# A change to a kernel

A Trainium2 kernel in raw Bass. Each change is traced through the code before it is run; then its result is given, and at the end why.

## The inputs

From the reference program:

~~~python
D_MODEL = 1024
BATCH = 1
SEQ = 512
DEPTH = 2
DEC_BATCH = 8
DEC_SEQ = 16
PAST_LEN = 256
CHUNK = 64
N_A_LAYERS = DEPTH // 2
N_B_LAYERS = DEPTH - N_A_LAYERS
MLSTM_INNER = 2 * D_MODEL
MLSTM_HEADS = 4
MLSTM_HEAD_DIM = MLSTM_INNER // MLSTM_HEADS
QKV_BLOCK = 4
CONV_WIDTH = 4
MLA_HEADS = 8
QK_NOPE_DIM = 128
QK_ROPE_DIM = 64
V_HEAD_DIM = 128
KV_LORA_RANK = 256
Q_LORA_RANK = 384
MLA_GATE_WIDTH = MLA_HEADS * V_HEAD_DIM
MLA_SCALE = 1.0 / math.sqrt(QK_NOPE_DIM + QK_ROPE_DIM)
ROPE_BASE = 10000.0
Q_BLOCK = 128
EPS = 1e-6
kernel_name = "yoco_mlstm_mla_stream_step"
~~~

The reference program's inputs, by name, type and shape:

~~~text
x_prompt: float32 [1, 512, 1024]
x_sample: float32 [8, 16, 1024]
state_mlstm_C: float32 [1, 8, 4, 512, 512]
state_mlstm_n: float32 [1, 8, 4, 512]
state_mlstm_m: float32 [1, 8, 4]
state_mlstm_conv: float32 [1, 8, 3, 2048]
cache_mla_ckv: float32 [8, 256, 256]
cache_mla_kpe: float32 [8, 256, 64]
a_norm_w: float32 [1, 1024]
a_w_in: float32 [1, 1024, 4096]
a_conv_w: float32 [1, 4, 2048]
a_conv_b: float32 [1, 2048]
a_w_q: float32 [1, 512, 4, 4]
a_w_k: float32 [1, 512, 4, 4]
a_w_v: float32 [1, 512, 4, 4]
a_w_gates: float32 [1, 6144, 8]
a_b_gates: float32 [1, 8]
a_outnorm_w: float32 [1, 2048]
a_skip: float32 [1, 2048]
a_w_out: float32 [1, 2048, 1024]
kv_norm_w: float32 [1024]
kv_w_dkv: float32 [1024, 320]
kv_latent_norm_w: float32 [256]
kv_w_uk: float32 [256, 8, 128]
kv_w_uv: float32 [256, 8, 128]
b_norm_w: float32 [1, 1024]
b_w_in: float32 [1, 1024, 1408]
b_q_norm_w: float32 [1, 384]
b_w_uq: float32 [1, 384, 1536]
b_w_out: float32 [1, 1024, 1024]
final_norm_w: float32 [1024]
~~~

## The kernel

This version passes the check below. Parts that the changes do not touch are left out, as marked.

~~~python
import math
from contextlib import ExitStack
import concourse.bass as bass
from concourse import mybir
F32 = mybir.dt.float32
BF16 = mybir.dt.bfloat16
ACT = mybir.ActivationFunctionType
ALU = mybir.AluOpType
AX_X = mybir.AxisListType.X
P = 128
SEQ, STREAMS, STEP, PAST = 512, 8, 16, 256
T = SEQ + STREAMS * STEP
TT = T // P
NP = SEQ // P
HALF = T // 2
D = 1024
KD = D // P
INNER = 2 * D
NI = INNER // P
HEADS, HD = 4, 512
KH = HD // P
TAPS = 4
HIST = TAPS - 1
PROMPT_X = HIST + SEQ
X_END = HIST + T
# ... lines 26 to 33 left out
KSCALE = float(HD) ** -0.5
ASCALE = float(128 + ROPE) ** -0.5
FAR = -1e30
# ... lines 37 to 43 stand in the diff
V_CB = V_CONV + NI * TAPS
V_ON = V_CB + NI
# ... lines 46 to 56 left out
R_ONEH = R_RESET + T
R_N = R_ONEH + HEADS
ARENA = 36976
# ... lines 60 to 65 left out
class Tally:
    def __init__(self, sem, step):
        self.sem, self.step, self.base, self.k, self.j, self.per = sem, step, 0, 0, None, 0
# ... lines 69 to 72 left out
class Counts:
    def __init__(self, eng):
        self.eng, self.of = eng, {}
    def tally(self, sem, step=1):
# ... lines 77 to 80 left out
    def up(self, sem, step=1):
        self.tally(sem, step).k += 1
        return step
    def skip(self, sem, n=1, step=1):
        self.tally(sem, step).k += n
    def all(self, sem, ahead=0, step=1):
        t = self.tally(sem, step)
        v = t.value(ahead)
        return v if t.j is not None or v > 0 else None
    def next(self, sem, step=1):
        v = self.all(sem, 1, step)
        self.skip(sem, 1, step)
        return v
    def rounds(self, times, body, first=0):
# ... lines 95 to 99 left out
        with self.eng.Fori(first + 1, first + times) as j:
# ... lines 101 to 103 left out
            for t in self.of.values():
                assert t.k == t.per, (t.sem, t.k, t.per)
        for t in self.of.values():
            t.base, t.k, t.j = t.base + times * t.per, 0, None
def program(nc, i, o):
    with ExitStack() as ctx:
        def sem(name):
            return ctx.enter_context(nc.semaphore(name))
        def pb(name, cols):
            return ctx.enter_context(nc.psum_tensor(name, [P, cols], F32))
        v_dram = nc.dram_tensor("v_scratch", [HEADS, TT, P, HD], F32, kind="Internal").ap()
        k_dram = nc.dram_tensor("k_scratch", [NI, P, T], F32, kind="Internal").ap()
# ... lines 116 to 118 left out
        bank = [pb(f"bank_{n}", 512) for n in range(4)]
        small = work[1][:, 512:1024]
# ... lines 121 to 127 stand in the diff
        def two(ap):
            return ap.rearrange("p (a b) -> p a b", a=2)
        def sb(name, shape, dt=F32):
            return ctx.enter_context(nc.sbuf_tensor(name, shape, dt))
        ident = sb("ident", [P, P])
# ... lines 133 to 137 left out
        xc = sb("xc", [P, NI, T])
# ... lines 139 to 144 left out
        arena = sb("arena", [P, ARENA])
        wq_rep = xc[:, NI - 1, 0:NI * 16].rearrange("p (a b c) -> p a b c", b=4, c=4)
        wqk = xc[:, NI - 1, NI * 16:2 * NI * 16].rearrange("p (a b c) -> p a b c", b=4, c=4)
        top, area = [0], [arena[:, :]]
# ... lines 149 to 156 left out
        def take(*dims):
            return shaped(cut(math.prod(dims)), dims)
        def take16(*dims):
            return shaped(cut(math.prod(dims) // 2).bitcast(BF16), dims)
        class Buffers:
            def __init__(self, stage, fill, free, bfill, bfree):
                def raised(what, which):
                    return {n: sem(f"{stage}_{what}_{n}") for n in which}
                self.fill, self.free = raised("work_filled", fill), raised("work_emptied", free)
                self.bfill, self.bfree = raised("bank_filled", bfill), raised("bank_emptied", bfree)
        A = Buffers("A", (0, 1), (0, 1), (), ())
# ... lines 168 to 170 left out
        Dd.fill, Dd.free = C.fill, C.free
        E = Buffers("E", (0, 1), (0, 1), range(4), range(4))
        F = Buffers("F", (0, 1), (0, 1), (), ())
# ... lines 174 to 180 stand in the diff
            prob_ready qb_ready tok_ready y_out dve_own act_own pool_own
            x1_in basis_ready rope_swapped vec_in base_in squares_summed masks_ready gate_mm gate_out gate_ready
# ... lines 183 to 189 stand in the diff
         x1_in, basis_ready, rope_swapped, vec_in, base_in, squares_summed, masks_ready, gate_mm, gate_out, gate_ready,
         out_squared, out_summed, out_root, own_kept, sample_out, sample_norm, sample_weighed, ys_out1,
         bc_mm, bc_out, m_rows, key_turned, kz_ready, kn_ready, q_ready, part_ready, part_added, exp_ready, score_mm, score_out, small_mm, small_out, upd_mm, upd_done,
# ... lines 193 to 200 stand in the diff
        c_in = [sem(f"c_in{n}") for n in range(CS)]
        c_out = [sem(f"c_out{n}") for n in range(CS)]
        block = ctx.enter_context(nc.Block())
        c_at = ARENA - CS * 4 * HD
        top[0] = c_at
# ... lines 206 to 208 left out
        top[0] = c_at
# ... lines 210 to 212 left out
        top[0] = 0
        w_mix.append(take(4, KH, P))
        top[0] = 0
# ... lines 216 to 218 left out
        hist = take(NI, STREAMS, HIST)
        wv_c = take(NI, 4)
# ... lines 221 to 231 stand in the diff
        assert a_end <= c_at - 3688, a_end
        top[0] = c_at
        ct = [take(4, HD) for _ in range(CS)]
        top[0] = 0
        vh = take(NP, HD)
# ... lines 237 to 250 stand in the diff
        wpar = take(2, P)
        hn = [take(HD) for _ in range(2)]
        cps = [take(HD) for _ in range(2)]
        kwsum = take(KH, P)
        ptsum = take(SEQ)
        gate_rows = ptsum[:, 0:HALF]
        q_new = ptsum.rearrange("p (a b) -> p a b", a=KH)
        st6, mv = take(TT, 6), take(TT, 2)
        tiny = take(TT, 8)
        den_s = take(16)
        nq = take(2)
        nqm = take(STREAMS)
        assert top[0] <= c_at - 3688, top[0]
        top[0] = c_at - 3688
        assert top[0] >= a_end, (top[0], a_end)
# ... lines 266 to 277 stand in the diff
        wi_col = take(HEADS)
# ... lines 279 to 285 left out
        later = take(2, P)
# ... lines 287 to 294 stand in the diff
        top[0] = 0
# ... lines 296 to 316 left out
        top[0] = k0
# ... lines 318 to 320 left out
        top[0] = q0
# ... lines 322 to 339 left out
        top[0] = 0
# ... lines 341 to 349 left out
        top[0] = 0
# ... lines 351 to 359 left out
        top[0] = 0
# ... lines 361 to 379 left out
        def leave(c):
# ... lines 381 to 388 stand in the diff
        KEY_TILES, QUERY_TILE = {KH: (0, 1), 2 * KH: (2, 3)}, 3 * KH
        MACS = KH * (KH - 1)
        def k_adds(n):
            head, i = divmod(n, KH)
# ... lines 393 to 398 stand in the diff
            return [NP, *range(NP)]
        def turn_bank(h, n):
            return (later_turns if h else first_turns)[n]
        def score_bank(h, t):
            banks = pair_bank if h else pair_bank + [bank[2], bank[3], stream_h]
# ... lines 404 to 409 left out
        def own_tiles(ap):
            return ap.rearrange("p (b t) -> p b t", t=STEP)
        def x_streams(s, tap, n=STEP):
            return xin[s][:, X_END:XPW].rearrange("p (b w) -> p b w", w=HIST + STEP)[:, :, tap:tap + n]
        @block.sync
        def _(sp):
# ... lines 416 to 429 left out
            for dst, name in [(hist, "hist"), (wq_c[:], "wq"), (gqk, "gqk"), (ident[:], "ident"), (gate_w[:, 0], "gate_v")]:
# ... lines 431 to 433 left out
            for dst, name in ((rowc[0:HEADS], "rows"), (n_t, "n0"), (bmask, "bmask"), (parity, "parity"), (later, "later"), (wq_rep, "wq_rep")):
                sp.dma_start(dst, i[name]).then_inc(misc_in, c.up(misc_in, 16))
            def load_weight(n, s, user):
# ... lines 437 to 446 stand in the diff
                if last == KH - 1:
# ... lines 448 to 454 stand in the diff
                sp.dma_start(ct[s % CS], i["c0"][s]).then_inc(c_in[s % CS], 16)
            for s in range(CS):
# ... lines 457 to 472 stand in the diff
                sp.wait_ge(pc_out, KH * h + q + 1)
                sp.dma_start(o["p_c"][h * KH + q], cps[q % 2]).then_inc(cp_out[q % 2], 16)
            sp.wait_ge(exp_rows, 1)
            sp.dma_start(m_dram[:, 0:T], m_row[0:HEADS]).then_inc(m_rows, 16)
            sp.dma_start(m_dram[:, T:T + P], wi_row[0:HEADS]).then_inc(m_rows, 16)
            def load_m(h):
                sp.wait_ge(m_rows, 16 * (h + 1))
                sp.wait_ge(exp_ready, TT * h)
                sp.wait_ge(qm_ready, h)
                sp.dma_start(mbw, m_dram[h:h + 1, :].to_broadcast([P, T + P])).then_inc(m_rows, 16)
            def stage_b(h):
                for n in range(STEPS):
# ... lines 485 to 496 left out
                    sp.wait_ge(upd_done, 4 * (s + 1))
# ... lines 498 to 584 left out
        def _(pe):
# ... lines 586 to 609 left out
            last.then_inc(A.fill[0], c.up(A.fill[0]))
# ... lines 611 to 618 left out
            def stage_a(n):
                s, last_x = n % 2, n == NI - 1
# ... lines 621 to 639 left out
                if not last_x and n:
                    last_products(n + 1, 1 - s)
# ... lines 642 to 661 stand in the diff
                            last = mm(bank[3][32 * r:32 * r + 32, 0:HALF], gate_w[:, q, h * KH + i, :],
                                      tiles[:, i, a * HALF:(a + 1) * HALF], start=h == 0 and q == 0 and k == 0,
                                      stop=h == HEADS - 1 and q == 1 and k == KH - 2, skip_group_check=True, tile_position=(0, 32 * r))
                last.then_inc(v_turned, 1)
            def plain_z(s):
                pe.wait_ge(w_in[2 * s + 1], c.next(w_in[2 * s + 1], step=16))
                if (due := c.all(A.free[1])) is not None:
                    pe.wait_ge(A.free[1], due)
# ... lines 670 to 673 left out
                last.then_inc(A.fill[1], c.up(A.fill[1]))
                c.skip(A.free[1])
            def plain_x(s):
                pe.wait_ge(A.free[0], c.all(A.free[0]))
# ... lines 678 to 680 left out
                last.then_inc(A.fill[0], c.up(A.fill[0]))
# ... lines 682 to 688 left out
            def first_product(n, s):
                pe.wait_ge(w_in[2 * s], c.next(w_in[2 * s], step=16))
                if isinstance(n, int) and n == 2:
                    pe.wait_ge(basis_x_ready, 2)
                    pe.wait_ge(A.free[0], c.all(A.free[0]))
# ... lines 694 to 696 left out
            def middle_products(n, s):
# ... lines 698 to 703 left out
                pe.wait_ge(A.free[1], c.all(A.free[1]))
# ... lines 705 to 709 left out
            def last_products(n, s):
                pe.wait_ge(prod_kept, c.next(prod_kept))
                product(0, ring[:, 2 * s, lower, :], xh[:, lower, 0:HALF], False, prod_mm)
                pe.wait_ge(prod_sum, c.all(prod_sum, ahead=1))
                product(1, w_mix[s][:, 3], xh[:, lower, HALF:T], True, A.fill[0])
                c.skip(A.free[0])
            def fourth_product(n, s, sums=3):
                pe.wait_ge(w_in[2 * s + 1], c.next(w_in[2 * s + 1], step=16))
                pe.wait_ge(prod_sum, c.all(prod_sum, ahead=sums))
# ... lines 719 to 729 left out
            for q in (1, 0):
                for a in range(2):
                    last = mm(bank[2 * q + a][0:HEADS, 0:HALF], gsel[:, a, q, :], gate_rows, start=True, stop=True)
                last.then_inc(G.fill[q], c.up(G.fill[q]))
            def turn_keys(h, tiles):
# ... lines 735 to 749 stand in the diff
            def broadcast_first_m():
                pe.wait_ge(sel_ready, 1)
# ... lines 752 to 766 left out
            def scores(h, t):
                if t == 0:
                    pe.wait_ge(part_added, keys_added(h))
                    pe.wait_ge(q_ready, h + 1)
                    if h:
                        pe.wait_ge(small_out, 2 * h)
                if h and t >= 2:
                    pe.wait_ge(score_out, TT * h + t - 1)
                q0 = t * P
                for q in range(KH):
                    last = mm(score_bank(h, t), k_t[:, q, q0:q0 + P], xc[:, h * KH + q, q0:q0 + WID[t]],
                              start=q == 0, stop=q == KH - 1)
                    if q == KH - 1:
                        last.then_inc(score_mm, 1)
                    if t == 0:
                        old_sum(h, q)
            def small_sums(h):
                if h == 0:
                    pe.wait_ge(bc_out, 1)
                    pe.wait_ge(G.bfree[0], c.all(G.bfree[0], ahead=1))
                    pe.wait_ge(cols_ready, 4)
                pe.wait_ge(score_out, TT * h + 1)
                key_sum(0)
                for t in range(1, NP):
                    pe.wait_ge(weights_summed, (NP - 1) * h + t)
# ... lines 792 to 800 stand in the diff
                    pe.wait_ge(kn_ready, 1)
                scores(0, t)
            turn_keys(0, range(3, TT))
            broadcast_first_m()
            pe.wait_ge(exp_rows, c.all(exp_rows, ahead=2))
            for q, row in enumerate((a_row, em_row, wu_row)):
# ... lines 807 to 812 left out
            pe.wait_ge(sel_ready, 2)
# ... lines 814 to 1067 left out
            def stage_e(p):
# ... lines 1069 to 1095 left out
                def scores(t):
                    n = (t + 1) * P
                    if t == 0:
                        pe.wait_ge(rotated, c.next(rotated))
                        if p == 0:
                            pe.wait_ge(tok_ready, c.next(tok_ready))
                    for a in range(2):
                        if (due := c.all(E.bfree[a])) is not None:
                            pe.wait_ge(E.bfree[a], due)
                        mm(bank[a][:, 0:n], qn[a][:, t * P:(t + 1) * P], kn[a][:, 0:n], start=True, stop=False)
                    for a in range(2):
                        rows = slice(a * ROPE, (a + 1) * ROPE)
                        op = mm(bank[a][:, 0:n], qpe[rows, t * P:(t + 1) * P], kpe[rows, 0:n], start=False, stop=True,
                                tile_position=(a * ROPE, 0))
                        op.then_inc(E.bfill[a], c.up(E.bfill[a]))
                        c.skip(E.bfree[a])
# ... lines 1112 to 1248 left out
        def _(act):
# ... lines 1250 to 1257 left out
            for a in range(2):
                op = nc.scalar.activation(rstd[:, a * HALF:(a + 1) * HALF], bank[a][:, 0:HALF], ACT.Sqrt,
                                          bias=eps_t[:], scale=1.0 / D)
                op.then_inc(root if a else act_own, c.up(root if a else act_own))
# ... lines 1262 to 1264 left out
            def weigh(dst, src, scale, parts):
# ... lines 1266 to 1271 left out
                nc.scalar.activation(dst, src, ACT.Copy, scale=scale).then_inc(part_ready, c.up(part_ready))
# ... lines 1273 to 1277 left out
            def stage_a(n):
                s, last_x = n % 2, n == NI - 1
                if (due := c.all(tail_kept, ahead=-1)) is not None:
                    act.wait_ge(tail_kept, due)
                nc.scalar.activation(x_streams(s, 0, HIST), hist[:, n], ACT.Copy).then_inc(act_own, c.up(act_own))
                act.wait_ge(A.free[0], c.next(A.free[0]))
                op = nc.scalar.activation(x_streams(s, HIST), own_tiles(xst[s]), ACT.Copy)
                op.then_inc(act_own, c.up(act_own))
# ... lines 1286 to 1294 stand in the diff
                    act.wait_ge(A.free[1], c.next(A.free[1]))
                    nc.scalar.activation(zs[s], zs[s], ACT.Silu).then_inc(zs_ready, c.up(zs_ready))
                if not last_x:
                    gate_z()
                if n and not last_x:
# ... lines 1300 to 1311 stand in the diff
                    act.wait_ge(basis_ready, 1)
                for out in range(KH):
                    weigh(None if i else k_acc[:, out, :], xc[:, n, :], wk_s[:, n, out:out + 1], part_a)
                if n in KEY_TILES:
                    act.wait_ge(basis_ready, 2)
# ... lines 1317 to 1327 stand in the diff
            leave(c)
            R = slice(0, HEADS)
            act.wait_ge(misc_in, c.next(misc_in, step=16))
            act.wait_ge(misc_in, c.all(misc_in, ahead=5, step=16))
            act.wait_ge(G.fill[1], c.next(G.fill[1]))
            for part, src in ((slice(0, HALF), bank[2][R, 0:HALF]), (slice(HALF, T), bank[3][R, 0:HALF])):
                op = nc.scalar.activation(fx[R, part], src, ACT.Identity, bias=rowc[R, R_BF:R_BF + 1])
                op.then_inc(act_own, c.up(act_own))
            act.wait_ge(act_own, c.all(act_own))
            nc.scalar.activation(t_row[R], fx[R], ACT.Abs).then_inc(act_own, c.up(act_own))
            act.wait_ge(act_own, c.all(act_own))
            nc.scalar.activation(t_row[R], t_row[R], ACT.Exp, scale=-1.0).then_inc(act_own, c.up(act_own))
            act.wait_ge(act_own, c.all(act_own))
            nc.scalar.activation(t_row[R], t_row[R], ACT.Ln, bias=ones_f[R, 0:1]).then_inc(softplus, c.up(softplus))
            def keep_key(h, m):
                act.wait_ge(key_turned, TT * h + m + 1)
# ... lines 1344 to 1346 left out
                if raised is kn_ready:
                    nc.scalar.activation(kh[:, :, t, :], src, ACT.Copy).then_inc(raised, 1)
                else:
                    nc.scalar.activation(kh[:, :, t, :], src, ACT.Copy, scale=cols[:, 2, t, h:h + 1]).then_inc(raised, 1)
            for m in range(3):
                keep_key(0, m)
            act.wait_ge(exp_args, c.next(exp_args))
            nc.scalar.activation(wi_row[R], wi_row[R], ACT.Exp).then_inc(exp_rows, c.up(exp_rows))
            act.wait_ge(exp_args, c.next(exp_args))
            nc.scalar.activation(dec_row[R], dec_row[R], ACT.Exp).then_inc(act_own, c.up(act_own))
            act.wait_ge(exp_args, c.next(exp_args))
            nc.scalar.activation(wu_row[R], wu_row[R], ACT.Exp).then_inc(act_own, c.up(act_own))
            act.wait_ge(exp_args, c.next(exp_args))
# ... lines 1360 to 1399 left out
            def turned(h, t):
# ... lines 1401 to 1403 left out
                for q in range(KH):
                    raised = turn_out if q == KH - 1 else act_own
                    on = V_ON + h * KH + q
                    op = nc.scalar.activation(h_t[:, q, t * P:(t + 1) * P], bank[0][:, q * P:(q + 1) * P], ACT.Copy,
                                              scale=vec[:, on:on + 1])
                    op.then_inc(raised, c.up(raised))
            def keep_c(h, q):
# ... lines 1411 to 1413 left out
                nc.scalar.activation(cps[q % 2], pair_bank[q % 2], ACT.Copy).then_inc(pc_out, 1)
# ... lines 1415 to 1418 left out
            assert adds[0] == KEYS_A
            def next_keys(h, out):
                if h + 1 < HEADS:
                    if out == 0:
# ... lines 1423 to 1428 stand in the diff
                normalise(h, 1)
                turned(h, 0)
# ... lines 1431 to 1438 stand in the diff
                turned(h, 3)
                next_keys(h, 2)
                keep_c(h, 2)
                next_keys(h, 3)
# ... lines 1443 to 1458 left out
            for m in range(1, OUT_PAIRS):
                act.wait_ge(prod_mm, out_product(m, FIRST))
                nc.scalar.activation(o1_kept, quarter[0], ACT.Copy).then_inc(prod_kept, c.up(prod_kept))
# ... lines 1462 to 1476 left out
            def root_of(out, width, summed=G.bfill[3]):
                act.wait_ge(summed, c.next(summed))
                for a in range(2):
                    op = nc.scalar.activation(out[:, a * HALF:(a + 1) * HALF], bank[a][:, 0:HALF], ACT.Sqrt,
                                              bias=eps_t[:], scale=1.0 / width)
# ... lines 1482 to 1595 left out
        def _(dve):
# ... lines 1597 to 1633 left out
            def slot_free(s):
                if (due := c.all(tail_kept, ahead=-1)) is not None:
                    dve.wait_ge(tail_kept, due)
            def stored(s):
                if (due := c.all(z_out[s], step=16)) is not None:
                    dve.wait_ge(z_out[s], due)
                c.skip(z_out[s], step=16)
            def plain_x(s):
                slot_free(s)
                dve.wait_ge(A.fill[0], c.next(A.fill[0]))
                op = v.tensor_tensor(two(xin[s][:, HIST:X_END]), halves(work[0]), two(rstd[:]), ALU.mult)
                op.then_inc(A.free[0], c.up(A.free[0]))
            def plain_z(s):
                dve.wait_ge(A.fill[1], c.next(A.fill[1]))
                stored(s)
                op = v.tensor_tensor(two(zs[s]), halves(work[1]), two(rstd[:]), ALU.mult)
                op.then_inc(A.free[1], c.up(A.free[1]))
            def finish_x(s):
                dve.wait_ge(A.fill[0], c.next(A.fill[0]))
                dve.wait_ge(prod_sum, c.all(prod_sum))
                op = v.tensor_tensor(xin[s][:, HIST + HALF:X_END], quarter[1], u4, ALU.add)
                op.then_inc(A.free[0], c.up(A.free[0]))
            def finish_z(s):
                dve.wait_ge(A.fill[1], c.next(A.fill[1]))
                op = v.tensor_tensor(zs[s][:, 0:HALF], quarter[3], u2, ALU.add)
                op.then_inc(A.free[1], c.up(A.free[1]))
            def middle_sums(n, s):
                c.skip(prod_mm)
# ... lines 1662 to 1668 stand in the diff
            def lower_right(s):
                dve.wait_ge(prod_mm, c.next(prod_mm))
                dve.wait_ge(prod_sum, c.all(prod_sum))
                stored(s)
                v.tensor_tensor(zs[s][:, HALF:T], quarter[3], u4, ALU.add).then_inc(prod_sum, c.up(prod_sum))
            def upper_left(s):
                slot_free(s)
                dve.wait_ge(prod_mm, c.next(prod_mm))
                v.tensor_copy(xin[s][:, HIST:HIST + HALF], quarter[0]).then_inc(prod_sum, c.up(prod_sum))
            def normalised_x():
                for k in range(KD):
                    raised = basis_x_ready if k == KD - 1 else dve_own
                    op = v.tensor_tensor(xh[:, k, :], xn[:, k, :], rstd[:], ALU.mult)
                    op.then_inc(raised, c.up(raised))
            def mixed_x():
                dve.wait_ge(basis_x_ready, c.all(basis_x_ready))
                left, right = slice(0, HALF), slice(HALF, T)
                op = v.tensor_tensor(x_mix[:, 0], xh[:, 0:KH, right], xh[:, 0:KH, left], ALU.subtract)
                op.then_inc(basis_x_ready, c.up(basis_x_ready))
                dve.wait_ge(basis_x_ready, c.all(basis_x_ready))
# ... lines 1689 to 1705 stand in the diff
                if n < 2:
# ... lines 1707 to 1710 left out
                else:
# ... lines 1712 to 1730 stand in the diff
                    op = v.scalar_tensor_tensor(a1, x_streams(s, tap), w, a1, ALU.mult, ALU.add)
                    op.then_inc(raised, c.up(raised))
                    if tap < TAPS - 1:
                        dve.wait_ge(dve_own, c.all(dve_own))
# ... lines 1735 to 1746 stand in the diff
                        lower_right(1 - s)
# ... lines 1748 to 1751 left out
            R = slice(0, HEADS)
# ... lines 1753 to 1756 left out
            dve.wait_ge(misc_in, c.next(misc_in, step=16))
            dve.wait_ge(misc_in, c.all(misc_in, ahead=5, step=16))
            dve.wait_ge(v_turned, (TT + 1) * HEADS)
            v.tensor_copy(gate_rows, bank[3][:, 0:HALF]).then_inc(gates_read, 1)
# ... lines 1761 to 1763 left out
            for a in range(2):
                part, raised = slice(a * HALF, (a + 1) * HALF), gates_read if a else dve_own
                op = v.tensor_scalar(a_row[R, part], bank[a][R, 0:HALF], rowc[R, R_BI:R_BI + 1], None, ALU.add)
                op.then_inc(raised, 1 if a else c.up(raised))
            dve.wait_ge(softplus, c.next(softplus))
# ... lines 1769 to 1864 left out
            def statistics(h, t):
                src = pair_bank[t % 2] if t < NP else stream_h
                own, den = tiny[:, t], den_s[:, S_DEN + t:S_DEN + t + 1]
                dve.wait_ge(pv_mm, TT * h + t + 1)
                v.bn_stats(st6[:, t], src).then_inc(dve_own, c.up(dve_own))
                if t == NP:
                    v.tensor_tensor(nqm, den_s[:, S_NQ:S_NQ + STREAMS], wq_mask[:, h], ALU.mult).then_inc(dve_own, c.up(dve_own))
                    dve.wait_ge(dve_own, c.all(dve_own))
                    v.reduce_sum(nq[:, 0:1], nqm, AX_X).then_inc(dve_own, c.up(dve_own))
                    dve.wait_ge(dve_own, c.all(dve_own))
                    v.tensor_tensor(nq[:, 1:2], nq[:, 0:1], den, ALU.add).then_inc(dve_own, c.up(dve_own))
                    dve.wait_ge(dve_own, c.all(dve_own))
                    den = nq[:, 1:2]
                v.scalar_tensor_tensor(own[:, 1:2], den, -1.0, den, ALU.mult, ALU.max).then_inc(dve_own, c.up(dve_own))
                dve.wait_ge(dve_own, c.all(dve_own))
                v.bn_aggr(mv[:, t], st6[:, t]).then_inc(dve_own, c.up(dve_own))
                v.tensor_tensor(own[:, 1:2], own[:, 1:2], cols[:, 1, t, h:h + 1], ALU.max).then_inc(dve_own, c.up(dve_own))
                dve.wait_ge(dve_own, c.all(dve_own))
                v.reciprocal(own[:, 2:3], own[:, 1:2]).then_inc(dve_own, c.up(dve_own))
                dve.wait_ge(dve_own, c.all(dve_own))
                op = v.tensor_scalar(own[:, 4:5], mv[:, t, 1:2], own[:, 2:3], None, ALU.mult)
                op.then_inc(dve_own, c.up(dve_own))
                dve.wait_ge(dve_own, c.all(dve_own))
                op = v.tensor_scalar(own[:, 3:4], own[:, 4:5], own[:, 2:3], EPS, ALU.mult, ALU.add)
                op.then_inc(var_ready, 1)
            def update(h, n):
                s, par = STEPS * h + n, n // KH
                for g in range(4):
# ... lines 1893 to 1896 left out
                    op.then_inc(upd_done, 1)
# ... lines 1898 to 1907 left out
            def add_skip(h, part, tile):
                dve.wait_ge(turn_out, TT * h + tile + 1)
                for q in range(KH):
                    n = h * KH + q
                    raised = y_added if q == KH - 1 else dve_own
                    v.scalar_tensor_tensor(h_t[:, q, part], xc[:, n, part], vec[:, V_SK + n:V_SK + n + 1],
                                           h_t[:, q, part], ALU.mult, ALU.add).then_inc(raised, c.up(raised))
# ... lines 1915 to 1925 left out
            for h in range(HEADS):
                keep_sums(h)
                statistics(h, 0)
# ... lines 1929 to 1938 stand in the diff
                update(h, 5)
                add_skip(h, slice(0, SEQ), NP - 1)
# ... lines 1941 to 1955 left out
            for s in range(CS):
                dve.wait_ge(c_out[s], 16 * HEADS * STEPS // CS)
# ... lines 1958 to 2181 left out
        def _(pool):
# ... lines 2183 to 2293 left out
            def inverse_root(h, t):
                own = tiny[:, t]
                pool.wait_ge(var_ready, TT * h + t + 1)
                g.tensor_tensor(own[:, 4:5], own[:, 3:4], half_neg, ALU.pow).then_inc(pool_own, c.up(pool_own))
                pool.wait_ge(pool_own, c.all(pool_own))
                g.tensor_tensor(own[:, 5:6], own[:, 4:5], own[:, 2:3], ALU.mult).then_inc(pool_own, c.up(pool_own))
                pool.wait_ge(pool_own, c.all(pool_own))
                op = g.tensor_scalar(own[:, 6:7], mv[:, t, 0:1], own[:, 5:6], -1.0, ALU.mult, ALU.mult)
                op.then_inc(pow_ready, 1)
            def add_k(h, t):
                if t == 1:
                    pool.wait_ge(kw_ready, KH * (h + 1))
                    first = kh[:, :, 0, :]
                else:
                    pool.wait_ge(pool_own, c.all(pool_own))
                    first = kwsum
                raised = kwsum_ready if t == NP - 1 else pool_own
                g.tensor_tensor(kwsum, first, kh[:, :, t, :], ALU.add).then_inc(raised, c.up(raised))
# ... lines 2312 to 2319 left out
            def sum_weights(h):
                if h:
                    pool.wait_ge(small_mm, 2 * h)
                for s in range(1, NP):
# ... lines 2324 to 2327 left out
                    op = g.tensor_tensor(ptsum[:, s * P:SEQ], first[:, s * P:SEQ], pt[:, OFF[s]:OFF[s] + WID[s]], ALU.add)
                    op.then_inc(weights_summed, 1)
            for h in range(HEADS):
                more = h + 1 < HEADS
                sum_weights(h)
                inverse_root(h, 0)
                if more:
                    new_queries(h + 1, (0, 1), q_new)
# ... lines 2336 to 2348 stand in the diff
                gated(h, slice(0, SEQ), 1)
                inverse_root(h, NP)
            gated(HEADS - 1, slice(SEQ, T), 2)
            c.skip(squares, KD)
            c.skip(squares_summed)
            pool.wait_ge(misc_in, 16 * 9)
# ... lines 2355 to 2417 left out
            def mix_gate_weights(p):
                w0, w1 = ring[:, 2 * p % SLOTS], ring[:, (2 * p + 1) % SLOTS]
# ... lines 2420 to 2505 left out
    after = token[:, None] > token[None, :]
# ... lines 2507 to 2576 left out
~~~

## The check

Each version is built for the chip and then run in the instruction-level simulator with its race detector on. The run must end, and the outputs must be finite and agree with the reference within bounds. A version can fail by a data race, a semaphore race, a deadlock, NaN or inf, wrong values, a read of memory that it has not written, or a refusal by the build. The simulator fills memory that was never written with NaN and refuses most reads of bytes that still belong to an earlier tile.

## Change 1, to the kernel above

~~~diff
--- before.py
+++ after.py
@@ -37,7 +37,6 @@
 OWN = PAST + STEP
 KEYS_W = 3 * OWN + 4 * P
 SLOTS = 4
-VS = 3
 CS = 4
 STEPS = 2 * KH
 V_CONV = 0
@@ -121,7 +120,8 @@
         stream_h = work[1][:, 0:512]
         pair_bank = [work[0][:, 0:512], work[0][:, 512:1024]]
         first_turns = [stream_h, bank[1], bank[0], bank[1], bank[0]]
-        later_turns = [pair_bank[0], pair_bank[1], bank[0], bank[1], bank[2]]
+        later_turns = [pair_bank[0], bank[0], bank[1], bank[2], pair_bank[1]]
+        acc_p, v_part = bank[0], [bank[1][:, 0:HALF], bank[2][:, 0:HALF]]
         quarter = [work[0][:, 0:HALF], work[0][:, 512:512 + HALF], work[1][:, 0:HALF], work[1][:, 512:512 + HALF]]
         def halves(buf):
             return buf[:, :].rearrange("p (a b) -> p a b", a=2)[:, :, 0:HALF]
@@ -174,7 +174,7 @@
         O = Buffers("O", (0, 1), (0, 1), (), ())
         H = Buffers("H", (0,), (), (), ())
         names = """const_in ones_ready squares root normed tap0 conv_done xc_ready gates_read tail_kept
-            vs_ready v_done v_turned zs_ready stage_left softplus exp_args exp_rows sel_ready cols_ready misc_in
+            vs_ready v_done v_mixed v_turned zs_ready stage_left softplus exp_args exp_rows sel_ready cols_ready misc_in
             hk_in hv_in hz_in qm_ready kw_ready kwsum_ready
             dmax_ready var_ready pow_ready y_ready out_done pair_in latents_ready rotated
             pair_done max_ready
@@ -183,7 +183,7 @@
             out_squared out_summed out_root own_kept sample_out sample_norm sample_weighed ys_out1
             bc_mm bc_out m_rows key_turned kz_ready kn_ready q_ready part_ready part_added exp_ready score_mm score_out small_mm small_out upd_mm upd_done pv_mm norm_done turn_mm turn_out pc_mm pc_out y_added weights_summed prod_mm prod_kept prod_sum y_mixed pool_mixed basis_x_ready """.split()
         (const_in, ones_ready, squares, root, normed, tap0, conv_done, xc_ready, gates_read, tail_kept,
-         vs_ready, v_done, v_turned, zs_ready, stage_left, softplus, exp_args, exp_rows, sel_ready, cols_ready, misc_in,
+         vs_ready, v_done, v_mixed, v_turned, zs_ready, stage_left, softplus, exp_args, exp_rows, sel_ready, cols_ready, misc_in,
          hk_in, hv_in, hz_in, qm_ready, kw_ready, kwsum_ready,
          dmax_ready, var_ready, pow_ready, y_ready, out_done, pair_in, latents_ready, rotated, pair_done, max_ready,
          prob_ready, qb_ready, tok_ready, y_out, dve_own, act_own, pool_own,
@@ -193,8 +193,7 @@
          pv_mm, norm_done, turn_mm, turn_out, pc_mm, pc_out, y_added, weights_summed, prod_mm, prod_kept, prod_sum, y_mixed, pool_mixed, basis_x_ready) = (sem(n) for n in names)
         x_in = [sem(f"x_in{n}") for n in range(4)]
         w_in = [sem(f"weights_in{n}") for n in range(SLOTS)]
-        v_out = [sem(f"v_out{n}") for n in range(VS)]
-        k_out = sem("k_out")
+        v_out, k_out = sem("v_out"), sem("k_out")
         z_out, cp_out = ([sem(f"{n}{s}") for s in range(2)] for n in ("z_out", "prompt_c_out"))
         keys_in = [sem(f"keys_in{n}") for n in range(3)]
         out_w_in = sem("out_weights_in")
@@ -221,11 +220,11 @@
         gate_w = take(2, NI, GP)
         xin = [take(XPW) for _ in range(2)]
         xst = [x[:, HIST + SEQ:X_END] for x in xin]
-        acc = [take(T) for _ in range(2)]
+        acc_s = [take(P) for _ in range(2)]
         zs = [take(T) for _ in range(2)]
         v_acc = take(KH, T)
         k_acc = take(KH, T)
-        v_tok = [take(HD) for _ in range(VS)]
+        v_tok = [take(HD) for _ in range(TT)]
         part_a = [take(T) for _ in range(4)]
         q_part = rstd[:, 0:KH * P].rearrange("p (a b) -> p a b", a=KH)
         a_end = top[0]
@@ -237,14 +236,14 @@
         assert top[0] == KH * KH * P
         k_t = take(KH, T)
         q_t = take(KH, P)
+        kc = take(KH, T)
         kh = take(KH, TT, P)
         v_s = [take(HD) for _ in range(2)]
         kz_at = top[0]
         kz = [take(2, KH, P) for _ in range(2)]
         zh = take(KH, T)
-        kc = take(KH, T)
+        h_t = take(KH, T)
         h_at = top[0]
-        h_t = take(KH, T)
         pt = take(DW)
         qm = take(KH, 2, P)
         mbw = take(T + P)
@@ -266,12 +265,12 @@
         half_neg = take(1)
         row_at = top[0]
         rowc = take(R_N)
-        part_b = [arena[:, row_at + n * T:row_at + (n + 1) * T] for n in range(2)]
-        assert 2 * T <= R_N
+        part_b = [arena[:, row_at + n * T:row_at + (n + 1) * T] for n in range(4)]
         m_row = take(T)
         wi_row = take(P)
         msel = take(T)
         wisel = take(P)
+        assert row_at + len(part_b) * T <= top[0]
         decsel = shaped(kwsum[:, 0, 0:HEADS * STREAMS], (HEADS, STREAMS))
         decb = take(HEADS, STREAMS)
         cols = take(3, TT, HEADS)
@@ -287,8 +286,7 @@
         m_out = take(1 + STREAMS)
         dec_row = take(STREAMS)
         assert top[0] <= c_at, top[0]
-        top[0] = h_at
-        fx = take(T)
+        fx = h_t[:, 0, :]
         top[0] = kz_at
         lf, b_row, a_row, a2, wu_row, em_row, t_row = (take(T) for _ in range(7))
         assert top[0] <= h_at
@@ -381,8 +379,7 @@
             c.eng.drain().then_inc(stage_left, 1)
             c.eng.wait_ge(stage_left, 4)
         def scratch_written(eng):
-            for n, written in enumerate(v_out):
-                eng.wait_ge(written, 16 * len(range(n, HEADS * TT, len(v_out))))
+            eng.wait_ge(v_out, 16 * HEADS * TT)
             eng.wait_ge(k_out, 16 * HEADS)
             for written in z_out:
                 eng.wait_ge(written, 16 * (NI // 2))
@@ -393,6 +390,11 @@
             firsts = sum((KH - 1) * len(outs) for tile, outs in KEY_TILES.items() if tile < n)
             return MACS * head + KH * i + firsts
         KEYS_A = k_adds(NI - 1)
+        def v_added(n, out, a=1):
+            head, i = divmod(n, KH)
+            return 2 * KH * ((KH - 1) * head + i - 1) + 2 * out + a + 1
+        def values_added(n):
+            return v_added(n, KH - 1) if n % KH else v_added(n - 1, KH - 1) if n else 0
         def keys_added(h):
             return KEYS_A + MACS * h if h else k_adds(3 * KH - 1)
         def turn_order(h):
@@ -437,10 +439,20 @@
                 if user is not None:
                     sp.wait_ge(user, c.next(user))
                 sp.dma_start(ring[:, s], i["stream"][n]).then_inc(w_in[s], c.up(w_in[s], 16))
+            def chunks(dram, h, part):
+                return dram[h * KH:(h + 1) * KH, :, part].rearrange("c p n -> p c n")
+            def load_k(h):
+                if h:
+                    sp.wait_ge(key_turned, TT * h)
+                else:
+                    sp.wait_ge(k_out, 16)
+                sp.dma_start(kc, chunks(k_dram, h, slice(0, T))).then_inc(hk_in, 16)
             for n in range(NI):
                 s = n % 2
                 for r in range(2):
                     load_weight(2 * n + SLOTS + r, 2 * s + r, A.fill[r])
+                if n == NI - 1:
+                    load_k(0)
                 sp.wait_ge(zs_ready, n + 1)
                 sp.dma_start(z_dram[n], zs[s]).then_inc(z_out[s], c.up(z_out[s], 16))
                 head, last = divmod(n, KH)
@@ -448,7 +460,7 @@
                     for t in range(TT):
                         m = TT * head + t
                         sp.wait_ge(vs_ready, m + 1)
-                        sp.dma_start(v_dram[head, t], v_tok[m % len(v_tok)]).then_inc(v_out[m % len(v_tok)], 16)
+                        sp.dma_start(v_dram[head, t], v_tok[t]).then_inc(v_out, 16)
                     sp.wait_ge(part_added, k_adds(n))
                     sp.dma_start(k_dram[head * KH:(head + 1) * KH].rearrange("c p n -> p c n"), k_acc).then_inc(k_out, 16)
             def load_c(s):
@@ -457,16 +469,9 @@
                 load_c(s)
             sp.wait_ge(stage_left, 4)
             scratch_written(sp)
-            def chunks(dram, h, part):
-                return dram[h * KH:(h + 1) * KH, :, part].rearrange("c p n -> p c n")
-            def load_k(h):
-                if h:
-                    sp.wait_ge(key_turned, TT * h)
-                sp.dma_start(kc, chunks(k_dram, h, slice(0, T))).then_inc(hk_in, 16)
             def load_v(h):
                 sp.dma_start(vh, v_dram[h, 0:NP].rearrange("t p n -> p t n")).then_inc(hv_in, 16)
                 sp.dma_start(v_s[h % 2], v_dram[h, NP]).then_inc(hv_in, 16)
-            load_k(0)
             load_v(0)
             sp.dma_start(o["conv"], tails[:]).then_inc(out_done, c.up(out_done, 16))
             def store_prompt_c(h, q):
@@ -642,20 +647,20 @@
             def turn_values(h):
                 if h == 0:
                     pe.wait_ge(const_in, 16 * 5)
-                pe.wait_ge(v_done, NI // HEADS * (h + 1))
+                pe.wait_ge(v_done, values_added(KH * h + KH - 1))
                 for t in range(TT):
                     m = TT * h + t
-                    if m >= 3:
+                    if t == 0:
+                        pe.wait_ge(xc_ready, KH * (h + 1))
+                    if t >= 3:
                         pe.wait_ge(vs_ready, m - 2)
                     for o in range(KH):
-                        last = nc.tensor.transpose(bank[m % 3][:, o * P:(o + 1) * P], v_acc[:, o, t * P:(t + 1) * P], ident[:])
+                        last = nc.tensor.transpose(bank[t % 3][:, o * P:(o + 1) * P], v_acc[:, o, t * P:(t + 1) * P], ident[:])
                     last.then_inc(v_turned, 1)
             def gates(h):
                 if h == 0:
                     pe.wait_ge(basis_ready, 1)
                 for q, tiles in enumerate((v_acc, xc[:, h * KH:(h + 1) * KH])):
-                    if q:
-                        pe.wait_ge(xc_ready, KH * (h + 1))
                     for k in range(0, KH, 2):
                         for r in range(4):
                             i, a = k + r // 2, r % 2
@@ -735,15 +740,17 @@
                 if tiles[0] == 0:
                     pe.wait_ge(hk_in, 16 * (h + 1))
                     if h:
-                        pe.wait_ge(pc_out, KH * h)
+                        pe.wait_ge(pc_out, KH * h - 1)
                     else:
                         pe.wait_ge(gates_read, 2)
                 for m in tiles:
                     t = turn_order(h)[m]
                     if h == 0 and m >= 3:
                         pe.wait_ge(kn_ready, m - 1)
-                    if h and m >= 2:
-                        pe.wait_ge(upd_done, 4 * (STEPS * h - 1) - 5 + m)
+                    if h and m == NP:
+                        pe.wait_ge(pc_out, KH * h)
+                    elif h and m:
+                        pe.wait_ge(upd_done, 4 * (STEPS * h - 1) - 4 + m)
                     for q in range(KH):
                         last = nc.tensor.transpose(turn_bank(h, m)[:, q * P:(q + 1) * P], kc[:, q, t * P:(t + 1) * P], ident[:])
                     last.then_inc(key_turned, 1)
@@ -792,9 +799,9 @@
                     key_sum(t)
                 pe.wait_ge(score_out, TT * (h + 1))
                 key_sum(NP).then_inc(small_mm, 1)
-            for t in range(2):
-                scores(0, t)
+            scores(0, 0)
             turn_keys(0, range(3))
+            scores(0, 1)
             pe.wait_ge(softplus, 1)
             for t in range(2, TT):
                 if t == NP:
@@ -1286,9 +1293,9 @@
                 act.wait_ge(act_own, c.all(act_own))
                 w0 = vec[:, n * TAPS + V_CONV:n * TAPS + V_CONV + 1]
                 b0 = vec[:, n + V_CB:n + V_CB + 1]
-                op = nc.scalar.activation(acc[s][:, 0:SEQ], xin[s][:, 0:SEQ], ACT.Identity, scale=w0, bias=b0)
+                op = nc.scalar.activation(acc_p[:, :], xin[s][:, 0:SEQ], ACT.Identity, scale=w0, bias=b0)
                 op.then_inc(act_own, c.up(act_own))
-                op = nc.scalar.activation(own_tiles(acc[s][:, SEQ:T]), x_streams(s, 0), ACT.Identity,
+                op = nc.scalar.activation(own_tiles(acc_s[s]), x_streams(s, 0), ACT.Identity,
                                           scale=w0, bias=b0)
                 op.then_inc(tap0, c.up(tap0))
                 def gate_z():
@@ -1300,12 +1307,33 @@
                     act.wait_ge(prod_mm, c.next(prod_mm))
                     nc.scalar.activation(p1_kept, quarter[0], ACT.Copy).then_inc(prod_kept, c.up(prod_kept))
                     c.skip(prod_mm, 4)
+                head, i = divmod(n, KH)
+                def weigh_values(outs):
+                    if i == 0 and head and outs[0] == 0:
+                        act.wait_ge(v_turned, (TT + 1) * head)
+                    for out in outs:
+                        w = wv_c[:, n, out:out + 1]
+                        if i == 0:
+                            op = nc.scalar.activation(v_acc[:, out, :], xin[s][:, HIST:X_END], ACT.Copy, scale=w)
+                            op.then_inc(v_mixed, c.up(v_mixed))
+                            continue
+                        for a in range(2):
+                            m = v_added(n, out, a)
+                            if m > 2:
+                                act.wait_ge(v_done, m - 2)
+                            x = xin[s][:, HIST + a * HALF:HIST + (a + 1) * HALF]
+                            nc.scalar.activation(v_part[a], x, ACT.Copy, scale=w).then_inc(v_mixed, c.up(v_mixed))
+                if i:
+                    weigh_values([0])
                 act.wait_ge(conv_done, c.next(conv_done))
-                nc.scalar.activation(xc[:, n, :], acc[s], ACT.Silu).then_inc(xc_ready, c.up(xc_ready))
+                op = nc.scalar.activation(xc[:, n, 0:SEQ], acc_p[:, :], ACT.Silu)
+                op.then_inc(act_own, c.up(act_own))
+                nc.scalar.activation(xc[:, n, SEQ:T], acc_s[s], ACT.Silu).then_inc(xc_ready, c.up(xc_ready))
+                act.wait_ge(act_own, c.all(act_own))
                 act.wait_ge(xc_ready, n + 1)
+                weigh_values(range(1 if i else 0, KH))
                 if last_x:
                     gate_z()
-                head, i = divmod(n, KH)
                 if i == 0 and head:
                     act.wait_ge(k_out, 16 * head)
                 if n == 0:
@@ -1317,11 +1345,10 @@
                     weigh_for_keys(0, KEY_TILES[n], part_a)
                 if i == KH - 1:
                     for t in range(TT):
-                        m = TT * head + t
                         act.wait_ge(v_turned, (TT + 1) * head + t + 1)
-                        if m >= len(v_tok):
-                            act.wait_ge(v_out[m % len(v_tok)], 16 * (m // len(v_tok)))
-                        nc.scalar.activation(v_tok[m % len(v_tok)], bank[m % 3][:, :], ACT.Copy).then_inc(vs_ready, c.up(vs_ready))
+                        if t == 0 and head:
+                            act.wait_ge(v_out, 16 * TT * head)
+                        nc.scalar.activation(v_tok[t], bank[t % 3][:, :], ACT.Copy).then_inc(vs_ready, c.up(vs_ready))
                 c.skip(tail_kept)
             for n in range(NI):
                 stage_a(n)
@@ -1423,6 +1450,7 @@
                         act.wait_ge(score_mm, TT * (h + 1))
                         if h == 0:
                             act.wait_ge(cols_ready, 4)
+                            act.wait_ge(m_rows, 32)
                     weigh_for_keys(h + 1, [out], part_b)
             for h in range(HEADS):
                 normalise(h, 0)
@@ -1431,8 +1459,8 @@
                 normalise(h, 2)
                 turned(h, 1)
                 normalise(h, 3)
+                next_keys(h, 0)
                 keep_c(h, 0)
-                next_keys(h, 0)
                 turned(h, 2)
                 keep_c(h, 1)
                 next_keys(h, 1)
@@ -1662,7 +1690,7 @@
                 dve.wait_ge(prod_mm, c.next(prod_mm))
                 dve.wait_ge(prod_kept, c.next(prod_kept))
                 v.tensor_tensor(u2, quarter[1], p1_kept, ALU.add).then_inc(prod_sum, c.up(prod_sum))
-                values(n, [2])
+                values(n, [1, 2])
                 dve.wait_ge(prod_mm, c.next(prod_mm))
                 dve.wait_ge(prod_sum, c.all(prod_sum))
                 v.tensor_tensor(u4, quarter[2], u2, ALU.add).then_inc(prod_sum, c.up(prod_sum))
@@ -1689,17 +1717,16 @@
                 op = v.tensor_tensor(x_mix[:, 1], xh[:, KH:KD, right], x_mix[:, 0], ALU.subtract)
                 op.then_inc(basis_x_ready, c.up(basis_x_ready))
             def values(n, outs):
-                x = xin[n % 2][:, HIST:X_END]
-                if n % KH == 0 and n and outs[0] == 0:
-                    dve.wait_ge(v_turned, (TT + 1) * (n // KH))
+                if n % KH == 0:
+                    c.skip(v_mixed, len(outs))
+                    return
                 for out in outs:
-                    w = wv_c[:, n, out:out + 1]
-                    if n % KH == 0:
-                        op = v.tensor_scalar(v_acc[:, out, :], x, w, None, ALU.mult)
-                    else:
-                        op = v.scalar_tensor_tensor(v_acc[:, out, :], x, w, v_acc[:, out, :], ALU.mult, ALU.add)
-                    raised = v_done if out == KH - 1 else dve_own
-                    op.then_inc(raised, c.up(raised))
+                    for a in range(2):
+                        dve.wait_ge(v_mixed, c.next(v_mixed))
+                        if a == 0 and out == outs[0] and (due := c.all(v_done)) is not None:
+                            dve.wait_ge(v_done, due)
+                        part = v_acc[:, out, a * HALF:(a + 1) * HALF]
+                        v.tensor_tensor(part, part, v_part[a], ALU.add).then_inc(v_done, c.up(v_done))
             def stage_a(n):
                 s, last_x = n % 2, n == NI - 1
                 c.skip(tail_kept)
@@ -1712,19 +1739,12 @@
                     finish_x(s)
                     if last_x:
                         lower_right(s)
-                dve.wait_ge(A.free[0], c.all(A.free[0]))
-                if n >= 2:
-                    dve.wait_ge(prod_sum, c.all(prod_sum))
-                if n:
-                    dve.wait_ge(v_done, n)
-                    dve.wait_ge(dve_own, c.all(dve_own))
-                values(n, [0, 1])
                 if n >= 2 and not last_x:
                     finish_z(s)
                 dve.wait_ge(tap0, c.next(tap0))
                 for tap in range(1, TAPS):
                     w = vec[:, n * TAPS + V_CONV + tap:n * TAPS + V_CONV + tap + 1]
-                    a0, a1 = acc[s][:, 0:SEQ], own_tiles(acc[s][:, SEQ:T])
+                    a0, a1 = acc_p[:, :], own_tiles(acc_s[s])
                     op = v.scalar_tensor_tensor(a0, xin[s][:, tap:tap + SEQ], w, a0, ALU.mult, ALU.add)
                     op.then_inc(dve_own, c.up(dve_own))
                     raised = conv_done if tap == TAPS - 1 else dve_own
@@ -1735,12 +1755,13 @@
                 if n == 0:
                     plain_z(s)
                 if last_x:
+                    values(n, range(KH))
                     finish_z(s)
-                if n == 0 or last_x:
-                    values(n, [2, 3])
-                    if n == 0:
-                        normalised_x()
+                elif n == 0:
+                    values(n, range(KH))
+                    normalised_x()
                 else:
+                    values(n, [0])
                     middle_sums(n, 1 - s)
                     values(n, [3])
                     if n < NI - 2:
@@ -1929,10 +1950,10 @@
                 update(h, 0)
                 statistics(h, 1)
                 update(h, 1)
+                statistics(h, 2)
+                statistics(h, 3)
                 if h:
                     add_skip(h - 1, slice(SEQ, T), NP)
-                statistics(h, 2)
-                statistics(h, 3)
                 update(h, 2)
                 update(h, 3)
                 update(h, 4)
@@ -2336,13 +2357,13 @@
                 inverse_root(h, 1)
                 if more:
                     new_queries(h + 1, (2,), q_new)
+                add_k(h, 1)
+                inverse_root(h, 2)
+                inverse_root(h, 3)
+                add_k(h, 2)
+                add_k(h, 3)
                 if h:
                     gated(h - 1, slice(SEQ, T), 2)
-                add_k(h, 1)
-                inverse_root(h, 2)
-                add_k(h, 2)
-                inverse_root(h, 3)
-                add_k(h, 3)
                 if more:
                     new_queries(h + 1, (3,), q_new)
                     sum_for_keys(range(KH), part_b)
~~~

### Trace

1. Hunks in order.
   - `VS` is dropped. `later_turns` is permuted. `acc_p`=bank 0 and `v_part`=banks 1 and 2 are new.
   - `v_mixed` is a new semaphore. `v_out` becomes a single semaphore.
   - Arena: `acc` becomes `acc_s`, `v_tok` has TT slots, `kc` moves below `kh`, `h_t` sits before `h_at`, `part_b` has four slots, `fx` is in `h_t`.
   - `v_added` and `values_added` are new. SP: `load_k(0)` is issued at n=15.
   - PE: `turn_values`, `gates`, `turn_keys` waits, `scores(0,1)` after three turns.
   - ACT: tap 0 into PSUM, `weigh_values`, split Silu, `v_tok`, `next_keys(h,0)` before `keep_c(h,0)`.
   - DVE: `values` only adds, and the old wait block is removed. `add_skip(h-1)` moves after statistics 3.
   - Pool: `gated(h-1)` moves after `add_k(h,3)`.

2. Counts. `v_added(1,0,0)`=8·0+0+0+1=1, `v_added(3,3)`=16+6+1+1=24, and `v_added(5,0,0)`=8·3+1=25. DVE raises `v_done` twice per out at i=1..3, so 24 per head and 96 in all. `values_added(3)`=24 matches PE's wait. ACT raises `v_mixed` four times at i=0 and eight times otherwise. DVE skips 4 at n=0 by `range(KH)`, and 1+2+1 at n=4. The counts agree.

3. Can ACT overwrite a `v_part` still being read? Number m waits for `v_done` ≥ m-2, and m-2 used the same half. At n=5, m=25 waits for 23. In between, PE put value turns in banks 1 and 2, but ACT waited for all five `v_turned` and copied them itself. PE's t=0..2 writes wait for `v_done` 24 and `xc_ready` 4. The first says both parts were read; the second follows ACT's Silu of bank 0. For t=3, m=3 waits for `vs_ready` 1, so bank 0 was copied. In head 1, m=8 waits for 6, which is copy m=5. No bank collision follows; the Trainium skill's PSUM page makes bank sharing by two engines an error, and here each hand-over has a wait.

4. Legality. `scalar_tensor_tensor` has one SBUF tensor and `a0` in PSUM; `tensor_tensor(part, part, v_part[a])` likewise has one PSUM input. The PSUM page allows at most one for VectorE. Outputs there are fp32; widths are 512 and 320, within one bank.

5. DVE's removed waits covered `A.free[0]`, `prod_sum`, `v_done` and `dve_own`. Do the taps read an unfinished `xin`? ACT waits `c.next(A.free[0])`, raised by `finish_x`, before tap 0, and DVE waits for `tap0`. `finish_z` reads `u2`; `middle_sums` already waited on `prod_sum` before forming `u4` from it. The accumulator's own read after write is covered by `c.all(v_done)` at each call's first out; later outs touch other columns.

6. ACT now reads `xin[s]`. Can DVE refill it early? Stage n sums for n+1 with `middle_sums(n, 1 - s)`, so the other slot, read by ACT at n-1, is refilled. At n=5 the reads of n=4 (where `values` only skips) precede the first `v_mixed` of n=5, awaited by `values(5,[0])`. At n=4, the eight of n=3 were already awaited. The exact `upper_left` call is left out.

7. First value of a head: ACT writes `v_acc` at n=4 after `v_turned` ≥ 6, which is five turns and one gate group. DVE adds at n=5 only after the `v_mixed` that follows. PE's read of `xc` in gates is covered since `turn_values` now waits `xc_ready` KH(h+1) at t=0.

8. Circular waits. At n=15 ACT weighs out 0, needing `v_done` of n=14, then waits `conv_done`; DVE does the taps, then `values(15, range(KH))`, then `finish_z`. ACT's `gate_z` follows all value weighing. Middle stages: `p1_kept` precedes out 0 on ACT, and DVE's middle sums need outs 1 and 2, issued after Silu, whose `conv_done` is earlier on DVE. No cycle shows.

9. `v_tok`: five slots per head, rewritten after `v_out` ≥ 80·head, the full total of stores then issued. The DMA page warns of a shared semaphore filled by a later DMA; here no store of the next head can be issued until `vs_ready` rises past that wait. Final total 320 agrees.

10. `load_k(0)` waits `k_out` ≥ 16 while up to three stores exist. Head 1's store needs `part_added`, which follows ACT's wait for `k_out` 16, so partial counts cannot mix. The destination: `vh` 0–2048, `k_t` to 4608, `q_t` to 5120, `kc` 5120–7680. What of stage A sits there? Lines 216–218 are left out. Stage A from `hist` on takes 384+64+2·16·GP+1590+256+1280+4·2560 columns. The load follows `load_weight` at n=15, whose `A.fill` waits, if a load is issued then, put it after the last products. This supports operands of those products being the only overlap, but the allocation is not printed. The arena sum itself is neutral: -1280+256 for the accumulators, +1024 for `v_tok`.

11. Rows: seven rows take 4480 columns from `kz_at`; `kz` plus `zh` is 4608, so `fx` at `h_t` does not overlap them, and `kc` is no longer near. `part_b` now takes 2560 columns; `R_N` is at least 1280 (the old assert) and 1536 follow, so the new assert holds. The new slots cover `m_row` and rows behind it. SP's reads of `m_row` and `wi_row` are closed by `m_rows` 32; `load_m(1)` is issued only after 32. PE's broadcast precedes the column products behind `cols_ready` 4, and `normalise(0,3)` follows DVE's row work.

12. `turn_keys`, h=1: m=0 in `pair_bank[0]` waits `pc_out` 3, covering q=0 and q=2. m=4 in `pair_bank[1]` waits 4. Banks 0, 1, 2 at m=1, 2, 3 wait `upd_done` 25, 26, 27; the old bank 0 at m=2 also had 25. Does `scores(1,1)` overwrite m=4 before ACT copies it? The score lines show no wait; the call site between them is left out, so this stays open, and no failure is shown.

13. Moved blocks. `gated(h-1)` waits on `add_skip(h-1)`, which now follows statistics 3; Pool's `inverse_root(h,2)` and `(h,3)` now precede it, so statistics do not wait on it. `next_keys(h,0)` has three products for four slots, so ACT can reach `keep_c(h,0)` without Pool. `add_k` keeps its `pool_own` waits. For h=0 the first scores use `pair_bank[0]` and the turns `stream_h`, bank 1 and bank 0, so moving `scores(0,1)` collides with nothing.

14. The printed lines show no fault. The riskiest new access is ACT's rewriting of `v_part`, closed by `act.wait_ge(v_done, m - 2)`. What remains is the unprinted tenant under `kc` and the reuse of `pair_bank[1]` after its turn moved last; either would be a race. The forecast is a pass.

Verdict before the run: it passes the check (chance of passing: 66 in 100).

### Result

The version failed with a data race.

~~~text
RaceCondition: Single-core race (core 0)
WRITE(arena) without proper synchronization with prior op READ(arena) that updates z_out0 to 128, but this WRITE only waited on z_out0 >= 112. The prior op is SDMA packets on HWDGE queue of SP (qSPDynamicHW) engines 0,1,2,3,4,5,6,7,8,9,10,11,12,13,14,15 (#85 on engine 0).
Prior Instruction I-200 :  SP DMACopy wait:S[zs_ready]>=15 out=[dt.float32@z_scratch_set+1146880:[[640, 128], [1, 640]]] in=[dt.float32@arena_set+13558:[[36976, 128], [1, 640]]] queue=qSPDynamicHW mode=Copy oob_is_err=True cce_op=AluOpType.bypass single_packet=False ant_dge_precooked=True  update:S[z_out0]+=16
Current Instruction I-5716 : DVE TensorCopy wait:S[dve_own]>=102 out=[dt.float32@arena_set+13184:[[36976, 4], [1, 640]]] in=[dt.float32@arena_set+12544:[[36976, 4], [1, 640]]]  update:S[dve_own]++1
~~~

## Trying a fix

I-200 is SP's store of `zs[0]` for n=14: it reads columns 13558 to 14197 and brings `z_out0` to 128. I-5716 is DVE's copy of `a_row` into `a2`; DVE had waited only for 112, in `stored`. Moving `kc` before `kh` raises `kz_at` from 8704 to 2048+2560+512+2560+2560+1024=11264, so `a2` starts at 11264+3·640=13184, inside `zs`; `wu_row` and `em_row` follow. `leave` joins the four compute engines, but none of its waits is for the stores. `load_k(0)` now precedes `scratch_written`, so `hk_in` no longer implies that the last `k_acc` and `v_tok` stores ended, and `pt` and `qm` likely lie there. All writers need the stores' completion; `leave` gives it to every engine, where a DVE wait on `z_out` would cover only the rows.

~~~diff
--- before.py
+++ after.py
@@ -379,4 +379,5 @@
             c.eng.drain().then_inc(stage_left, 1)
             c.eng.wait_ge(stage_left, 4)
+            scratch_written(c.eng)
         def scratch_written(eng):
             eng.wait_ge(v_out, 16 * HEADS * TT)
~~~

Every engine now waits for `z_out` 128, `v_out` 320 and `k_out` 64 before any write of the next stage, so the row tiles and the later tenants follow the store reads. SP issues those stores before its own `stage_left` wait. A deadlock would need Pool's last key adds to come after its unprinted `leave` call, which is unlikely. The space total is unchanged. The larger risk is a second fault hidden so far, such as the reuse of `pair_bank[1]` in `scores(1, 1)`. Chance of passing: 68 in 100.

The patched version passed the check.

The run confirms that waiting for the stores cures the race; the patched version was not run on a chip. It adds more order than needed: compute engines that never write under `zs` wait too. "before any write of the next stage" is false: `load_k(0)` still writes `kc` after `k_out` 16. That `a2` starts "inside `zs`" is also false: it starts at 13184, 374 columns below `zs`, and its last 266 columns reach into it. The place of `qm` and Pool's `leave` call rest on left-out lines; `pt` starts at 18432, inside `k_acc` (17398 to 19957). DVE's waits on both `z_out` before `a2` would be narrower; this is untested.

## Why change 1 failed

The rule comes from the DMA page of the Trainium skill: only the full completion count says that a DMA is done with its bytes. A drain waits for its own engine alone, so the drains in `leave` do not cover a DMA that SP issued. Before the change the rows ended at 13184, below the old `zs` at 14582, so placement alone protected them. A chip could store damaged z in partitions 0 to 3; not run, and timing may hide it.

The trace in hindsight. Step 11 failed. It checked the seven rows against `fx` and `kc` only ("`fx` at `h_t` does not overlap them") and never against stage A tenants with stores in flight. Yet it had the row size, 4480, and step 10 had the tile list. From `kz_at` 11264 the rows reach 15744. `assert a_end <= c_at - 3688` caps `a_end` at 25096, and `zs` plus the four 2560-column tiles after it take 11520, so `zs` starts at 13576 at most: the assert alone made the overlap a live question. The exact start needs unprinted lines, but the shortfall of the wait was printed: `stored(s)` lags one store per slot.

Step 10 tested the moved tile `kc`, not the tiles it pushed up. Step 14 therefore ranked the wrong residual risks. The `pair_bank[1]` doubt of step 12 concerns lines the patched version keeps, and it passed. The `v_part` and `v_tok` reasoning is not contradicted by the message.

To carry over. When a hand-made arena layout changes, recompute the offsets of the tiles that slide, and for each new overlay check that each of its writers is ordered after the completion of every DMA that may still read or write the old tenant there; a compute engine's drain does not cover a DMA that SP issued.
